# Load semaphores for the input rows in the setup block, and placement of the compression MLP's hidden tiles in the R1 buffer

A Trainium2 kernel in raw Bass, reviewed for correctness before it was run.

## The reference

~~~python
import jax
import jax.numpy as jnp
from jax import lax
import numpy as np
D_MODEL = 1024
BATCH = 1
SEQ = 512
DEPTH = 2
DEC_BATCH = 8
DEC_SEQ = 8
PAST_LEN = 1024
PAGE_SIZE = 128
MIX_WIDTH = D_MODEL
HEAD_DIM = 64
NSA_HEADS = 8
NSA_KV_HEADS = 2
NSA_GROUP = NSA_HEADS // NSA_KV_HEADS
NSA_WIDTH = NSA_HEADS * HEAD_DIM
KV_WIDTH = NSA_KV_HEADS * HEAD_DIM
CMP_STRIDE = 16
CMP_BLOCK = 2 * CMP_STRIDE
CMP_HIDDEN = 4 * HEAD_DIM
SLC_BLOCK = 64
SLC_TOP_N = 16
WINDOW = 512
SLC_QBLK = 64
WIN_QBLK = 128
FORCED_SCORE = 1.0e4
N_KV_SLOTS = 4
HG_WIDTH = MIX_WIDTH - NSA_WIDTH
HG_HEADS = 4
HG_DK = HG_WIDTH // HG_HEADS
HG_DV = HG_DK
HG_CHUNK = 32
D_FF = 4 * D_MODEL
ROPE_THETA = 10000.0
EPS = 1e-6
PROJ_SIZES = [NSA_WIDTH] + [KV_WIDTH] * 6 + [3 * NSA_HEADS] + [HG_WIDTH] * 4
IN_WIDTH = sum(PROJ_SIZES)
kernel_name = 'nsa_hgrn2_parallel_hybrid_step'
def rms_norm(x, g):
    xf = x.astype(jnp.float32)
    y = xf * lax.rsqrt(jnp.mean(xf * xf, axis=-1, keepdims=True) + EPS)
    return (y * g.astype(jnp.float32)).astype(x.dtype)
def rope(x, pos):
    half = HEAD_DIM // 2
    inv_freq = ROPE_THETA ** (-jnp.arange(half, dtype=jnp.float32) / half)
    ang = pos.astype(jnp.float32)[:, None] * inv_freq[None, :]
    cos = jnp.cos(ang)[None, :, None, :]
    sin = jnp.sin(ang)[None, :, None, :]
    xf = x.astype(jnp.float32)
    x1, x2 = xf[..., :half], xf[..., half:]
    return jnp.concatenate([x1 * cos - x2 * sin, x2 * cos + x1 * sin], axis=-1).astype(x.dtype)
def masked_softmax(s, mask):
    s = jnp.where(mask, s.astype(jnp.float32), -jnp.inf)
    m = jnp.max(s, axis=-1, keepdims=True)
    m = jnp.where(jnp.isfinite(m), m, 0.0)
    e = jnp.exp(s - m)
    return e / jnp.maximum(jnp.sum(e, axis=-1, keepdims=True), 1e-30)
def split_proj(p):
    cuts = [int(c) for c in np.cumsum(PROJ_SIZES)[:-1]]
    return jnp.split(p, cuts, axis=-1)
def compress(rows, pos_emb, w1, b1, w2):
    B, L, hk, d = rows.shape
    ch = rows.reshape(B, L // CMP_STRIDE, CMP_STRIDE, hk, d)
    blk = jnp.concatenate([ch[:, :-1], ch[:, 1:]], axis=2) + pos_emb[None, None, :, None, :]
    flat = jnp.moveaxis(blk, 2, 3).reshape(B, -1, hk, CMP_BLOCK * d)
    return jax.nn.gelu(flat @ w1 + b1) @ w2
def window_band(qg, k, v):
    B, T = qg.shape[:2]
    nb = T // WIN_QBLK
    nsh = WINDOW // WIN_QBLK
    def band(a):
        ap = jnp.pad(a, ((0, 0), (WINDOW, 0), (0, 0), (0, 0)))
        ap = ap.reshape(B, nb + nsh, WIN_QBLK, NSA_KV_HEADS, HEAD_DIM)
        return jnp.concatenate([ap[:, j:j + nb] for j in range(nsh + 1)], axis=2)
    kb, vb = band(k), band(v)
    qb = qg.reshape(B, nb, WIN_QBLK, NSA_KV_HEADS, NSA_GROUP, HEAD_DIM)
    q_pos = jnp.arange(T).reshape(nb, WIN_QBLK)
    k_pos = (jnp.arange(nb) * WIN_QBLK - WINDOW)[:, None] + jnp.arange((nsh + 1) * WIN_QBLK)[None, :]
    diff = q_pos[:, :, None] - k_pos[:, None, :]
    mask = (diff >= 0) & (diff < WINDOW) & (k_pos[:, None, :] >= 0)
    s = jnp.einsum('bcqgnd,bcsgd->bcqgns', qb, kb) * (HEAD_DIM ** -0.5)
    p = masked_softmax(s, mask[None, :, :, None, None, :])
    o = jnp.einsum('bcqgns,bcsgd->bcqgnd', p.astype(vb.dtype), vb)
    return o.reshape(B, T, NSA_KV_HEADS, NSA_GROUP, HEAD_DIM)
def window_dense(qg, q_pos, k, v, k_pos):
    s = jnp.einsum('btgnd,bsgd->btgns', qg, k) * (HEAD_DIM ** -0.5)
    diff = q_pos[:, None] - k_pos[None, :]
    mask = (diff >= 0) & (diff < WINDOW)
    p = masked_softmax(s, mask[None, :, None, None, :])
    return jnp.einsum('btgns,bsgd->btgnd', p.astype(v.dtype), v)
def nsa_attention(q, q_rot, q_pos, gates, kv_all, win_k, win_v, win_pos,
                  kn_cmp, cmp_pos, cmp_w1, cmp_b1, cmp_w2):
    B, Tq = q.shape[:2]
    L = kv_all.shape[1]
    Lp = -(-L // SLC_BLOCK) * SLC_BLOCK
    kv_all = jnp.pad(kv_all, ((0, 0), (0, Lp - L), (0, 0), (0, 0), (0, 0)))
    k_cmp, v_cmp, k_slc, v_slc = kv_all[:, :, 0], kv_all[:, :, 1], kv_all[:, :, 2], kv_all[:, :, 3]
    scale = HEAD_DIM ** -0.5
    qg = q.reshape(B, Tq, NSA_KV_HEADS, NSA_GROUP, HEAD_DIM)
    qrg = q_rot.reshape(B, Tq, NSA_KV_HEADS, NSA_GROUP, HEAD_DIM)
    kc = rms_norm(compress(k_cmp, cmp_pos[0], cmp_w1[0], cmp_b1[0], cmp_w2[0]), kn_cmp)
    vc = compress(v_cmp, cmp_pos[1], cmp_w1[1], cmp_b1[1], cmp_w2[1])
    n_cmp = kc.shape[1]
    c_end = jnp.arange(n_cmp) * CMP_STRIDE + CMP_BLOCK - 1
    c_mask = c_end[None, :] <= q_pos[:, None]
    s = jnp.einsum('btgnd,bcgd->btgnc', qg, kc) * scale
    p_cmp = masked_softmax(s, c_mask[None, :, None, None, :])
    o_cmp = jnp.einsum('btgnc,bcgd->btgnd', p_cmp.astype(vc.dtype), vc)
    n_sel = Lp // SLC_BLOCK
    imp = jnp.pad(jnp.sum(p_cmp, axis=3), ((0, 0), (0, 0), (0, 0), (0, 1)))
    imp = jnp.sum(imp.reshape(B, Tq, NSA_KV_HEADS, n_sel, SLC_BLOCK // CMP_STRIDE), axis=-1)
    blk = jnp.arange(n_sel)[None, :]
    cur = (q_pos // SLC_BLOCK)[:, None]
    forced = (blk == 0) | (blk == cur) | (blk == cur - 1)
    visible = blk * SLC_BLOCK <= q_pos[:, None]
    imp = jnp.where(forced[None, :, None, :], FORCED_SCORE, imp)
    imp = jnp.where(visible[None, :, None, :], imp, -jnp.inf)
    n_top = min(SLC_TOP_N, n_sel)
    _, sel = lax.top_k(imp, n_top)
    kb = k_slc.reshape(B, n_sel, SLC_BLOCK, NSA_KV_HEADS, HEAD_DIM).transpose(0, 3, 1, 2, 4)
    vb = v_slc.reshape(B, n_sel, SLC_BLOCK, NSA_KV_HEADS, HEAD_DIM).transpose(0, 3, 1, 2, 4)
    qbs = SLC_QBLK if Tq % SLC_QBLK == 0 else Tq
    nqb = Tq // qbs
    gather = jax.vmap(jax.vmap(lambda a, i: a[i]))
    def slc_block(args):
        qb, ib, pb = args
        ii = ib.transpose(0, 2, 1, 3).reshape(B, NSA_KV_HEADS, qbs * n_top)
        kg = gather(kb, ii).reshape(B, NSA_KV_HEADS, qbs, n_top * SLC_BLOCK, HEAD_DIM)
        vg = gather(vb, ii).reshape(B, NSA_KV_HEADS, qbs, n_top * SLC_BLOCK, HEAD_DIM)
        kpos = (ii[..., None] * SLC_BLOCK + jnp.arange(SLC_BLOCK)).reshape(B, NSA_KV_HEADS, qbs, -1)
        mask = (kpos <= pb[None, None, :, None]).transpose(0, 2, 1, 3)[:, :, :, None, :]
        sc = jnp.einsum('bqgnd,bgqsd->bqgns', qb, kg) * scale
        pr = masked_softmax(sc, mask)
        return jnp.einsum('bqgns,bgqsd->bqgnd', pr.astype(vg.dtype), vg)
    def to_blocks(a):
        return jnp.moveaxis(a.reshape(B, nqb, qbs, *a.shape[2:]), 1, 0)
    o_slc = lax.map(slc_block, (to_blocks(qrg), to_blocks(sel), q_pos.reshape(nqb, qbs)))
    o_slc = jnp.moveaxis(o_slc, 0, 1).reshape(B, Tq, NSA_KV_HEADS, NSA_GROUP, HEAD_DIM)
    if win_pos is None:
        o_win = window_band(qrg, win_k, win_v)
    else:
        o_win = window_dense(qrg, q_pos, win_k, win_v, win_pos)
    shp = (B, Tq, NSA_HEADS, HEAD_DIM)
    o = (o_cmp.reshape(shp) * gates[..., 0:1] + o_slc.reshape(shp) * gates[..., 1:2]
         + o_win.reshape(shp) * gates[..., 2:3])
    return o.reshape(B, Tq, NSA_WIDTH)
def hgrn2(q, f_pre, i, g, lb, s0, out_gain):
    B, T, _ = q.shape
    C = HG_CHUNK if T % HG_CHUNK == 0 else T
    nc = T // C
    def heads(a):
        return a.reshape(B, nc, C, HG_HEADS, HG_DK).transpose(0, 1, 3, 2, 4)
    z = f_pre.astype(jnp.float32)
    lbf = lb.astype(jnp.float32)
    log_f = jnp.logaddexp(jnp.log(lbf), jnp.log1p(-lbf) + jax.nn.log_sigmoid(z))
    key = (1.0 - lbf) * jax.nn.sigmoid(-z)
    qh = heads(jax.nn.silu(q.astype(jnp.float32)))
    kh = heads(key)
    vh = heads(i.astype(jnp.float32))
    b = jnp.cumsum(heads(log_f), axis=3)
    qe = qh * jnp.exp(b)
    ke = kh * jnp.exp(-b)
    causal = jnp.tril(jnp.ones((C, C), dtype=bool))
    a = jnp.where(causal, jnp.einsum('bnhcd,bnhsd->bnhcs', qe, ke), 0.0)
    o_intra = jnp.einsum('bnhcs,bnhse->bnhce', a, vh)
    b_last = b[:, :, :, -1:, :]
    kd = kh * jnp.exp(b_last - b)
    decay = jnp.exp(b_last[:, :, :, 0, :])
    def step(S, inp):
        qe_n, kd_n, v_n, dec_n = inp
        o_n = jnp.einsum('bhcd,bhde->bhce', qe_n, S)
        S = dec_n[..., None] * S + jnp.einsum('bhcd,bhce->bhde', kd_n, v_n)
        return S, o_n
    s_fin, o_inter = lax.scan(step, s0.astype(jnp.float32),
                              (jnp.moveaxis(qe, 1, 0), jnp.moveaxis(kd, 1, 0),
                               jnp.moveaxis(vh, 1, 0), jnp.moveaxis(decay, 1, 0)))
    o = o_intra + jnp.moveaxis(o_inter, 0, 1)
    o = o.transpose(0, 1, 3, 2, 4).reshape(B, T, HG_HEADS, HG_DV)
    o = rms_norm(o, out_gain) * jax.nn.sigmoid(g.astype(jnp.float32)).reshape(B, T, HG_HEADS, HG_DV)
    return o.reshape(B, T, HG_WIDTH).astype(q.dtype), s_fin
def run_trunk(x, pos, nsa_cache, page_table, win_cache, hg_state,
              attn_norm_g, w_in, q_norm_g, k_norm_g, cmp_pos, cmp_w1, cmp_b1, cmp_w2,
              hg_lb_param, hg_norm_g, w_out, mlp_norm_g, w_up, w_down):
    prompt = nsa_cache is None
    B, T, _ = x.shape
    lb_all = jnp.cumsum(jax.nn.softmax(hg_lb_param.astype(jnp.float32), axis=0), axis=0)
    lb_all = lb_all - lb_all[0]
    def kv_heads(a):
        return a.reshape(B, T, NSA_KV_HEADS, HEAD_DIM)
    out_nsa, out_win, out_hg = [], [], []
    for l in range(DEPTH):
        h = rms_norm(x, attn_norm_g[l])
        (q, k_cmp, v_cmp, k_slc, v_slc, k_win, v_win, gate_pre,
         hq, hf, hi, hg) = split_proj(h @ w_in[l])
        q = rms_norm(q.reshape(B, T, NSA_HEADS, HEAD_DIM), q_norm_g[l])
        q_rot = rope(q, pos)
        k_slc = rope(rms_norm(kv_heads(k_slc), k_norm_g[l, 1]), pos)
        k_win = rope(rms_norm(kv_heads(k_win), k_norm_g[l, 2]), pos)
        v_win = kv_heads(v_win)
        nsa_rows = jnp.stack([kv_heads(k_cmp), kv_heads(v_cmp), k_slc, kv_heads(v_slc)], axis=2)
        win_rows = jnp.stack([k_win, v_win], axis=2)
        gates = jax.nn.sigmoid(gate_pre).reshape(B, T, NSA_HEADS, 3)
        if prompt:
            kv_all = nsa_rows
            wk, wv, wpos = k_win, v_win, None
            s0 = jnp.zeros((B, HG_HEADS, HG_DK, HG_DV), jnp.float32)
        else:
            past = nsa_cache[l, page_table].reshape(B, -1, N_KV_SLOTS, NSA_KV_HEADS, HEAD_DIM)
            kv_all = jnp.concatenate([past, nsa_rows], axis=1)
            buf = win_cache[l]
            n_buf = buf.shape[1]
            wk = jnp.concatenate([buf[:, :, 0], k_win], axis=1)
            wv = jnp.concatenate([buf[:, :, 1], v_win], axis=1)
            wpos = jnp.concatenate([pos[0] - n_buf + jnp.arange(n_buf, dtype=pos.dtype), pos])
            s0 = hg_state[l]
        o_nsa = nsa_attention(q, q_rot, pos, gates, kv_all, wk, wv, wpos, k_norm_g[l, 0],
                              cmp_pos[l], cmp_w1[l], cmp_b1[l], cmp_w2[l])
        o_hg, s_fin = hgrn2(hq, hf, hi, hg, lb_all[l], s0, hg_norm_g[l])
        x = x + jnp.concatenate([o_nsa, o_hg], axis=-1) @ w_out[l]
        h2 = rms_norm(x, mlp_norm_g[l])
        x = x + jnp.square(jax.nn.relu(h2 @ w_up[l])) @ w_down[l]
        out_nsa.append(nsa_rows)
        out_win.append(win_rows[:, T - min(WINDOW, T):] if prompt else win_rows)
        out_hg.append(s_fin)
    return x, jnp.stack(out_nsa), jnp.stack(out_win), jnp.stack(out_hg)
def setup_inputs(seed: int = 0) -> dict:
    key = jax.random.key(seed)
    ks = jax.random.split(key, 24)
    n_pages = PAST_LEN // PAGE_SIZE
    n_used = DEC_BATCH * n_pages
    n_pool = n_used + n_used // 4
    win_buf = min(WINDOW, PAST_LEN)
    def nrm(k, shape, scale):
        return scale * jax.random.normal(k, shape, jnp.float32)
    def gain(k, shape):
        return 1.0 + nrm(k, shape, 0.02)
    page_table = jax.random.permutation(ks[5], n_pool)[:n_used].reshape(DEC_BATCH, n_pages).astype(jnp.int32)
    return {
        'x_prompt': nrm(ks[0], (BATCH, SEQ, D_MODEL), 1.0),
        'x_sample': nrm(ks[1], (DEC_BATCH, DEC_SEQ, D_MODEL), 1.0),
        'cache_nsa_kv': nrm(ks[2], (DEPTH, n_pool, PAGE_SIZE, N_KV_SLOTS, NSA_KV_HEADS, HEAD_DIM), 1.0),
        'cache_win_kv': nrm(ks[3], (DEPTH, DEC_BATCH, win_buf, 2, NSA_KV_HEADS, HEAD_DIM), 1.0),
        'state_hgrn': nrm(ks[4], (DEPTH, DEC_BATCH, HG_HEADS, HG_DK, HG_DV), 0.5),
        'page_table': page_table,
        'attn_norm_g': gain(ks[6], (DEPTH, D_MODEL)),
        'w_in': nrm(ks[7], (DEPTH, D_MODEL, IN_WIDTH), D_MODEL ** -0.5),
        'q_norm_g': gain(ks[8], (DEPTH, HEAD_DIM)),
        'k_norm_g': gain(ks[9], (DEPTH, 3, HEAD_DIM)),
        'cmp_pos': nrm(ks[10], (DEPTH, 2, CMP_BLOCK, HEAD_DIM), 0.1),
        'cmp_w1': nrm(ks[11], (DEPTH, 2, CMP_BLOCK * HEAD_DIM, CMP_HIDDEN), (CMP_BLOCK * HEAD_DIM) ** -0.5),
        'cmp_b1': nrm(ks[12], (DEPTH, 2, CMP_HIDDEN), 0.01),
        'cmp_w2': nrm(ks[13], (DEPTH, 2, CMP_HIDDEN, HEAD_DIM), CMP_HIDDEN ** -0.5),
        'hg_lb_param': nrm(ks[14], (DEPTH, HG_WIDTH), 0.1),
        'hg_norm_g': gain(ks[15], (DEPTH, HG_DV)),
        'w_out': nrm(ks[16], (DEPTH, MIX_WIDTH, D_MODEL), MIX_WIDTH ** -0.5),
        'mlp_norm_g': gain(ks[17], (DEPTH, D_MODEL)),
        'w_up': nrm(ks[18], (DEPTH, D_MODEL, D_FF), D_MODEL ** -0.5),
        'w_down': nrm(ks[19], (DEPTH, D_FF, D_MODEL), D_FF ** -0.5),
    }
def reference(x_prompt, x_sample, cache_nsa_kv, cache_win_kv, state_hgrn, page_table,
              attn_norm_g, w_in, q_norm_g, k_norm_g, cmp_pos, cmp_w1, cmp_b1, cmp_w2,
              hg_lb_param, hg_norm_g, w_out, mlp_norm_g, w_up, w_down):
    past_len = page_table.shape[1] * cache_nsa_kv.shape[2]
    pos_prompt = jnp.arange(x_prompt.shape[1], dtype=jnp.int32)
    pos_sample = past_len + jnp.arange(x_sample.shape[1], dtype=jnp.int32)
    y_prompt, p_nsa, p_win, p_hg = run_trunk(
        x_prompt, pos_prompt, None, None, None, None,
        attn_norm_g, w_in, q_norm_g, k_norm_g, cmp_pos, cmp_w1, cmp_b1, cmp_w2,
        hg_lb_param, hg_norm_g, w_out, mlp_norm_g, w_up, w_down)
    y_sample, s_nsa, s_win, s_hg = run_trunk(
        x_sample, pos_sample, cache_nsa_kv, page_table, cache_win_kv, state_hgrn,
        attn_norm_g, w_in, q_norm_g, k_norm_g, cmp_pos, cmp_w1, cmp_b1, cmp_w2,
        hg_lb_param, hg_norm_g, w_out, mlp_norm_g, w_up, w_down)
    return (y_prompt, y_sample, p_nsa, p_win, p_hg, s_nsa, s_win, s_hg)
_drawn_inputs = setup_inputs
def setup_inputs(seed=0):
    import zlib
    import numpy as np
    out = dict(_drawn_inputs(seed))
    spreads = {}
    factors = {'q_norm_g': 8.0, 'k_norm_g': 3.837, 'cmp_b1': 8.0, 'hg_norm_g': 6.23, 'mlp_norm_g': 3.662}
    for name, (base, spread) in spreads.items():
        noise = np.random.default_rng([zlib.crc32(name.encode()), seed]).standard_normal(out[name].shape)
        drawn = base * np.exp(spread * noise) if base else spread * noise
        out[name] = jnp.asarray(drawn.astype(out[name].dtype))
    for name, factor in factors.items():
        out[name] = (out[name] * factor).astype(out[name].dtype)
    return out
~~~

## The kernel before

This version failed with a semaphore race:

~~~text
SemaphoreRace: PE (I-103) waits for semaphore $101 x_loaded >= 16, which can be met by SP (I-53) (incremented it to 16) and also by SP (I-57) (incremented it to 80): on hardware the wait may pass after either.
~~~

Parts that the change does not touch are left out, as marked.

~~~python
from contextlib import ExitStack
import numpy as np
import concourse.bass as bass
from concourse import mybir
F32 = mybir.dt.float32
F32R = mybir.dt.float32r
BF16 = mybir.dt.bfloat16
I32 = mybir.dt.int32
U32 = mybir.dt.uint32
ALU = mybir.AluOpType
ACT = mybir.ActivationFunctionType
AX = mybir.AxisListType.X
P = 128
DM = 1024
KC = DM // P
SEQ = 512
NB = 8
DT = 8
NS = NB * DT
N = SEQ + NS
HALF = N // 2
NT = SEQ // P
TT = NT + 1
DEPTH = 2
HD = 64
NH = 8
NKV = 2
NG = NH // NKV
PAST = 1024
PAGE = 128
NPG = PAST // PAGE
HH = 4
CH = 32
NCK = P // CH
WINB = 512
DFF = 4096
FFC = DFF // P
CST = 16
CHID = 256
NCP = SEQ // CST
NCS = PAST // CST
NCC = NB * NCS
NCALL = NCC + NCP
SLOT = 4096
EPS = 1e-6
NEG = -1e30
C_Q, C_KV, C_WIN, C_HQ, C_HF, C_HI, C_HG, C_END = 0, 512, 1024, 1304, 1816, 2328, 2840, 3352
WINW = C_HQ - C_WIN
CONST_W = {}
def _halved(a):
    return (np.asarray(a, np.float32).view(np.uint32) >> 16).astype(np.uint16).view(np.float32)
def _constants():
# ... lines 53 to 68 left out
    pos = np.concatenate([np.arange(SEQ), PAST + np.tile(np.arange(DT), NB), np.zeros(P - NS)]).astype(np.float32)
    inv = (np.float32(10000.0) ** (-np.arange(HD // 2, dtype=np.float32) / np.float32(HD // 2))).astype(np.float32)
    ang = (pos[:, None] * inv[None]).astype(np.float32).reshape(TT, P, HD // 2).transpose(1, 0, 2)
    put("cos", np.cos(ang.astype(np.float64)))
    put("sin", np.sin(ang.astype(np.float64)))
# ... lines 74 to 88 left out
    put("blkidx", np.tile(np.arange(16), (P, 1)))
    put("batch", (i[:, None] // DT % 4 == np.arange(4)[None]))
    n = np.arange(N)
    put("scan", np.tile(np.where(n < SEQ, n % CH != 0, (n - SEQ) % DT != 0), (P, 1)))
    return np.concatenate(cols, axis=1)
CONSTANTS = _constants()
def rows_of(t):
    return P if t < NT else NS
def build(nc, x_prompt, x_sample, cache_nsa_kv, cache_win_kv, state_hgrn, page_table,
# ... lines 98 to 100 left out
    NPOOL = cache_nsa_kv.shape[1]
    with ExitStack() as ctx:
        def sb(name, cols, dt=F32):
            return ctx.enter_context(nc.sbuf_tensor(name, [P, cols], dt))
        sems = {}
        sem_scope = ctx.enter_context(ExitStack())
        def sem(name):
            if name not in sems:
                sems[name] = sem_scope.enter_context(nc.semaphore(name))
            return sems[name]
        lasting = {}
        def lasting_sem(name):
            if name not in lasting:
                lasting[name] = ctx.enter_context(nc.semaphore(name))
# ... lines 115 to 121 left out
        pages = ctx.enter_context(nc.sbuf_tensor("pages", [1, NB * NPG], I32))
        XT = sb("XT", KC * N)[:, :].rearrange("p (c n) -> p c n", c=KC)
        OT_ = sb("OT", KC * N)
        OT = OT_[:, :].rearrange("p (c n) -> p c n", c=KC)
        rstd = sb("rstd", N)
        rtok = sb("rtok", TT)[:, :]
        par_all = sb("par_all", DEPTH * 40)[:, :].rearrange("p (l c) -> p l c", l=DEPTH)
        par = sb("par", 40)
        eps = sb("epsc", 1)[:, 0:1]
        one = sb("onec", 1)[:, 0:1]
        gain = sb("gain", 3 * HD)
        psum = ctx.enter_context(nc.psum_tensor("bank", [P, 8 * 512], F32))
        bank = [psum[:, i * 512:(i + 1) * 512] for i in range(8)]
        def cutter(tensor, start=0):
            at = [start]
            def cut(n):
                at[0] += n
                assert at[0] <= tensor.shape[1], at
                return tensor[:, at[0] - n:at[0]]
            return cut
        def const(name, rows=P):
            o, w = CONST_W[name]
            return cst[0:rows, o:o + w]
        ident, ones, ones64 = const("ident"), const("ones"), const("ones64")
        ident16, causal16 = const("ident16").bitcast(BF16), const("causal16").bitcast(BF16)
        G_ATTN, G_MLP, G_HG, G_KC, P_B1, P_LBA, P_OM, P_LNOM, P_HB = 0, 8, 16, 17, 18, 22, 26, 30, 34
        def col(i):
            return par[:, i:i + 1]
        def bc(ap, n):
            return ap.unsqueeze(2).to_broadcast([ap.shape[0], ap.shape[1], n])
        GW = 256
        GWX = (C_HQ - C_KV) // 3
        RAW = sb("RAW", 2 * KC * GWX)
        wx = []
        def open_wx():
            scope = ctx.enter_context(ExitStack())
            wx.append((scope, scope.enter_context(nc.sbuf_tensor(f"WX{len(wx)}", [P, 2 * KC * GWX], F32R, side="right"))))
        def wx_half(i, cols):
            return wx[-1][1][:, i * KC * GWX:i * KC * GWX + cols]
        open_wx()
        P_LB, NROW = P_LBA, P_LBA + HH
        def granule_of_projection(l, c, w):
            return w_in[l].rearrange("(c p) n -> p c n", p=P)[:, :, c:c + w]
        W0 = RAW[:, 0:KC * GW].rearrange("p (c n) -> p c n", c=KC)
        def w0_part(i):
            return wx_half(i, KC * GW).rearrange("p (c n) -> p c n", c=KC)
        NG1 = 13
        def load_first_projection(sp, l, i):
            sp.dma_start(RAW[:, i * KC * GWX:i * KC * GWX + KC * GW].rearrange("p (c n) -> p c n", c=KC),
                         granule_of_projection(l, (C_HF, C_HQ)[i], GW)).then_inc(lasting_sem(f"p_w_raw{i}"), 16)
        def first_hi(act, l):
            act.wait_ge(lasting_sem("p_w_raw0"), 16 * (l * ((NG1 + 1) // 2) + 1))
            act.activation(w0_part(0), W0, ACT.Copy).then_inc(sem("w0_hi"), 1)
        def first_lo(eng, chunks):
            eng.wait_ge(sem("w0_hi"), 1)
            eng.tensor_tensor(w0_part(1)[:, chunks], W0[:, chunks], w0_part(0)[:, chunks].bitcast(F32), ALU.subtract)
        setup_scope = ExitStack()
        lbt = setup_scope.enter_context(nc.sbuf_tensor("lbt", [P, 40], F32))
        xin = [setup_scope.enter_context(nc.sbuf_tensor(f"xin{i}", [P, SLOT], F32)) for i in range(2)]
        rows = OT_[0:DEPTH * NROW, 0:P]
        def x_columns(u):
            t = u // 2
            return XT[:, u % 2 * 4:u % 2 * 4 + 4, t * P:(t + 1) * P]
        def exp_ln_tables(act):
            act.preload_act_table_set("natural_log_exp_and_others")
        with nc.Block() as block:
            @block.sync
            def _(sp):
                sp.dma_start(cst[:, 0:2 * P], constants[:, 0:2 * P]).then_inc(sem("ident_loaded"), 16)
                for t in range(NT):
                    sp.dma_start(xin[0][:, t * DM:(t + 1) * DM], x_prompt[0, t * P:(t + 1) * P, :]).then_inc(sem("x_loaded"), 16)
                sp.dma_start(xin[1][0:NS, 0:DM], x_sample.rearrange("b t c -> (b t) c")).then_inc(sem("x_loaded"), 16)
                load_first_projection(sp, 0, 0)
                sp.dma_start(cst[:, 2 * P:], constants[:, 2 * P:]).then_inc(sem("const_loaded"), 16)
                load_first_projection(sp, 0, 1)
                sp.dma_start(pages[:, :], page_table.rearrange("(o a) b -> o (a b)", o=1)).then_inc(sem("pages_loaded"), 16)
                sp.wait_ge(sem("pages_loaded"), 16)
                sp.wait_ge(sem("const_loaded"), 16)
            @block.scalar
            def _(act):
                exp_ln_tables(act)
                for l in range(DEPTH):
                    r = l * NROW
                    for src, w, c0 in ((attn_norm_g[l].rearrange("(c p) -> c p", p=P), KC, G_ATTN),
                                       (mlp_norm_g[l].rearrange("(c p) -> c p", p=P), KC, G_MLP),
                                       (hg_norm_g[l].rearrange("(c p) -> c p", p=P), 1, G_HG),
                                       (cmp_b1[l].rearrange("k (c p) -> (k c) p", p=P), 4, P_B1),
                                       (hg_lb_param[l].rearrange("(c p) -> c p", p=P), HH, P_LB)):
                        act.dma_start(rows[r + c0:r + c0 + w, :], src).then_inc(sem("rows_loaded"), 16)
                    for kv in range(NKV):
                        act.dma_start(rows[r + G_KC:r + G_KC + 1, kv * HD:(kv + 1) * HD], k_norm_g[l, 0:1, :]
                                      ).then_inc(sem("rows_loaded"), 16)
                act.wait_ge(sem("lb_centred"), 1)
                act.activation(lbt[:, 16:24], lbt[:, 16:24], ACT.Exp).then_inc(sem("lb_exp"), 1)
                act.wait_ge(sem("lb_ready"), 1)
                act.activation(lbt[:, 32:40], lbt[:, 32:40], ACT.Ln).then_inc(sem("lb_ln"), 1)
                for u in range(4, 8):
                    act.wait_ge(sem("x_turned"), u + 1)
                    act.activation(x_columns(u), bank[u % 4].rearrange("p (c n) -> p c n", c=4), ACT.Copy)
                first_hi(act, 0)
            @block.gpsimd
            def _(pool):
                first_lo(pool, slice(KC // 2, KC))
            @block.tensor
            def _(pe):
                pe.wait_ge(sem("ident_loaded"), 16)
                def turn_x(t):
                    pe.wait_ge(sem("x_loaded"), 16 * (t + 1))
                    for u in (2 * t, 2 * t + 1):
                        if u >= 4:
                            pe.wait_ge(sem("x_kept"), u - 3)
                        for c in range(4):
                            ins = pe.transpose(bank[u % 4][:, c * P:(c + 1) * P],
                                               xin[0][:, t * DM + (u % 2 * 4 + c) * P:t * DM + (u % 2 * 4 + c + 1) * P], ident)
                        ins.then_inc(sem("x_turned"), 1)
                turn_x(0)
                turn_x(1)
                pe.wait_ge(sem("rows_loaded"), 16 * 7 * DEPTH)
                pe.transpose(bank[5][:, 0:DEPTH * NROW], rows, ident[0:DEPTH * NROW, 0:DEPTH * NROW]
                             ).then_inc(sem("rows_turned"), 1)
                turn_x(2)
                turn_x(3)
                pe.wait_ge(sem("x_loaded"), 16 * TT)
                for c in range(KC):
                    ins = pe.transpose(bank[4][:, c * NS:(c + 1) * NS], xin[1][0:NS, c * P:(c + 1) * P], ident[0:NS, 0:NS])
                ins.then_inc(sem("x_turned"), 1)
            @block.vector
            def _(dve):
                dve.memset(eps, EPS)
                dve.memset(one, 1.0)
                dve.memset(par_all[:, :, P_HB:40], 0.0).then_inc(sem("cleared"), 1)
                for u in range(4):
                    dve.wait_ge(sem("x_turned"), u + 1)
                    dve.tensor_copy(x_columns(u), bank[u % 4].rearrange("p (c n) -> p c n", c=4)).then_inc(sem("x_kept"), 1)
                dve.wait_ge(sem("rows_turned"), 1)
                turned = bank[5][:, 0:DEPTH * NROW].rearrange("p (l c) -> p l c", l=DEPTH)
                dve.tensor_copy(par_all[:, :, 0:P_LB], turned[:, :, 0:P_LB])
                step(dve, dve.tensor_copy(lbt[:, 0:8].rearrange("p (l c) -> p l c", l=DEPTH), turned[:, :, P_LB:NROW]),
                     "dve_done")
                step(dve, dve.tensor_tensor(lbt[:, 8:12], lbt[:, 0:4], lbt[:, 4:8], ALU.max), "dve_done")
                step(dve, dve.tensor_tensor(lbt[:, 16:20], lbt[:, 0:4], lbt[:, 8:12], ALU.subtract), "dve_done")
                step(dve, dve.tensor_tensor(lbt[:, 20:24], lbt[:, 4:8], lbt[:, 8:12], ALU.subtract), "lb_centred")
                dve.wait_ge(sem("lb_exp"), 1)
                step(dve, dve.tensor_tensor(lbt[:, 8:12], lbt[:, 16:20], lbt[:, 20:24], ALU.add), "dve_done")
                step(dve, dve.reciprocal(lbt[:, 12:16], lbt[:, 8:12]), "dve_done")
                step(dve, dve.tensor_tensor(lbt[:, 16:20], lbt[:, 16:20], lbt[:, 12:16], ALU.mult), "dve_done")
                step(dve, dve.tensor_tensor(lbt[:, 20:24], lbt[:, 20:24], lbt[:, 12:16], ALU.mult), "dve_done")
                step(dve, dve.tensor_tensor(lbt[:, 24:28], lbt[:, 16:20], lbt[:, 20:24], ALU.add), "dve_done")
                step(dve, dve.tensor_tensor(lbt[:, 24:28], lbt[:, 24:28], lbt[:, 16:20], ALU.subtract), "dve_done")
                step(dve, dve.tensor_scalar(lbt[:, 28:32], lbt[:, 24:28], -1.0, 1.0, ALU.mult, ALU.add), "dve_done")
                step(dve, dve.tensor_scalar(lbt[:, 32:36], lbt[:, 24:28], 1e-15, None, ALU.max), "dve_done")
                step(dve, dve.tensor_scalar(lbt[:, 36:40], lbt[:, 28:32], 1e-15, None, ALU.max), "lb_ready")
                dve.wait_ge(sem("lb_ln"), 1)
                for src, ln in ((24, 32), (28, 36)):
                    step(dve, dve.tensor_scalar(lbt[:, 8:12], lbt[:, src:src + 4], 1e-15, NEG, ALU.is_lt, ALU.mult),
                         "dve_done")
                    step(dve, dve.tensor_tensor(lbt[:, ln:ln + 4], lbt[:, ln:ln + 4], lbt[:, 8:12], ALU.add), "dve_done")
                dve.tensor_copy(par_all[:, 1, P_LBA:P_LBA + 4], lbt[:, 32:36])
                dve.tensor_copy(par_all[:, 1, P_OM:P_OM + 4], lbt[:, 28:32])
                dve.tensor_copy(par_all[:, 1, P_LNOM:P_LNOM + 4], lbt[:, 36:40])
                dve.memset(par_all[:, 0, P_LBA:P_LBA + 4], NEG)
                dve.memset(par_all[:, 0, P_OM:P_OM + 4], 1.0)
                dve.memset(par_all[:, 0, P_LNOM:P_LNOM + 4], 0.0)
                dve.wait_ge(sem("x_turned"), 2 * NT + 1)
                dve.tensor_copy(XT[:, :, SEQ:N], bank[4][:, :].rearrange("p (c n) -> p c n", c=KC))
                first_lo(dve, slice(0, KC // 2))
        setup_scope.close()
        class Split:
            def __init__(self, scope, name, l, landed, transfers, ready):
                def tile(n, cols, dt):
                    return scope.enter_context(nc.sbuf_tensor(f"{name}{n}_{l}", [P, cols], dt))
                self.name = name
                self.landed, self.transfers = landed, transfers
                self.raw = [RAW[:, i * KC * GWX:(i + 1) * KC * GWX] for i in range(2)]
                self.wh, self.wl = ([wx_half(i, KC * GWX), tile(n, KC * GWX, F32R)]
                                    for i, n in enumerate(("wh1", "wl1")))
                self.ready = ready
                self.ah = tile("ah", KC * N, F32R)[:, :].rearrange("p (c n) -> p c n", c=KC)
                self.al = tile("al", KC * N, F32R)[:, :].rearrange("p (c n) -> p c n", c=KC)
            def granule(self, tiles, i, w):
                return tiles[i % 2][:, 0:KC * w].rearrange("p (c n) -> p c n", c=KC)
        def load_granule(sp, S, i, src):
            if i >= 2 + S.ready:
                sp.wait_ge(sem(S.name + "w_lo"), i - 1 - S.ready)
            sp.dma_start(S.granule(S.raw, i, src.shape[2]), src).then_inc(S.landed[i % 2], 16)
        def split_hi(act, S, i, w, used):
            act.wait_ge(S.landed[i % 2], 16 * S.transfers(i))
            if i >= 2:
# ... lines 310 to 362 left out
        def norm_logs(act, name):
            act.wait_ge(sem(name + "_summed"), 1)
            for s in range(2):
                ins = act.activation(rstd[:, halves(s)], bank[s][:, 0:HALF], ACT.Ln, bias=eps, scale=1.0 / DM)
            step(act, ins, "act_done")
        def clear_semaphores():
# ... lines 369 to 380 left out
        def layer(l):
            R1_N, R2_N = 18392, 8960
            mix_scope = ExitStack()
            R1 = mix_scope.enter_context(nc.sbuf_tensor(f"R1_{l}", [P, R1_N], F32))
            cut = cutter(R1)
            kvw_tok = cut(TT * (512 + WINW)).rearrange("p (t c) -> p t c", t=TT)
            kv_tok = kvw_tok[:, :, 0:512]
            win_tok = kvw_tok[:, :, 512:512 + WINW]
            R_HI = TT * 512 + TT * WINW
            hi_tok = cut(TT * 512).rearrange("p (t c) -> p t c", t=TT)
            q_tok = cut(TT * 512).rearrange("p (t c) -> p t c", t=TT)
            R_HG = R_HI + 2 * TT * 512
            hq = cut(HH * N).rearrange("p (h n) -> p h n", h=HH)
# ... lines 394 to 399 left out
            FT = [hf, hq, hg]
            TOK = ([(q_tok, C_Q + j * GW, GW, j) for j in range(2)] + [(kvw_tok, C_KV + j * GWX, GWX, j) for j in range(3)]
# ... lines 402 to 406 left out
            NF = NG1F * 4
            NTOK = len(TOK) * TT
            HACT = 16
            PB = 6
            def units_before(i):
                return 4 * i if i <= NG1F else NF + TT * (i - NG1F)
            proj_scope = ExitStack()
            cut = cutter(proj_scope.enter_context(nc.sbuf_tensor(f"qk_{l}", [P, 316], F32)))
# ... lines 415 to 423 left out
            def rotate(eng, done, dst, src, ab, t, nh):
                F = HD // 2
# ... lines 426 to 432 left out
            with nc.Block() as block:
# ... lines 434 to 442 left out
                def _(pool):
                    for i, (c, w) in enumerate(G1):
                        if i:
                            split_lo(pool, S1, i, w)
                        if i == 10:
                            pool.wait_ge(sem("gain_loaded"), 48)
                            pool.wait_ge(sem("q_rstd"), 2)
                            for t in range(TT):
                                scaled(pool, "pool_done", q_tok[:, t], q_tok[:, t], qkr[:, t * NH:(t + 1) * NH], NH, 0)
                @block.tensor
                def _(pe):
                    first_products(pe, bank[2:6], S1, 0, GW, "n1_out", lambda c: c + 1)
                    pe.wait_ge(sem("n1_added"), KC - 1)
                    for t in range(TT):
                        tok = slice(t * P, (t + 1) * P) if t < NT else slice(N - P, N)
                        pe.matmul(bank[0][:, HALF + t:HALF + t + 1], rstd[:, tok], ones[:, 0:1], start=True, stop=True)
# ... lines 459 to 466 left out
                    for n in range(NTOK):
                        u = NF + n
                        i, t = NG1F + n // TT, n % TT
                        w = G1[i][1]
                        pe.wait_ge(sem("p_w_lo"), i)
# ... lines 472 to 481 left out
                def _(act):
# ... lines 483 to 489 left out
                    act.activation(rstd[:, :], rstd[:, :], ACT.Exp, scale=-0.5).then_inc(sem("n1_rstd"), 1)
                    step(act, act.activation(rtok, bank[0][:, HALF:HALF + TT], ACT.Ln, bias=eps, scale=1.0 / DM), "act_done")
                    step(act, act.activation(rtok, rtok, ACT.Exp, scale=-0.5), "act_done")
                    def next_hi(i):
# ... lines 494 to 502 left out
                    def keep_tokens(n):
                        i, t = n // TT, n % TT
                        u = NF + n
                        dst, _, w, j = TOK[i]
# ... lines 507 to 520 left out
                        ins.then_inc(sem("proj_kept"), 1)
                        if t == TT - 1:
                            next_hi(NG1F + i)
                        b = i - 3
                        if dst is kvw_tok and b >= 0:
# ... lines 526 to 530 left out
                            step(act, ins, "act_done")
                        if t == TT - 1 and (dst is q_tok and j == 1 or dst is kvw_tok and b >= 0):
                            x, name = (qkr[:, 0:40], "q_rstd") if dst is q_tok else (qkr[:, 40 + 10 * b:50 + 10 * b], "k_rstd")
                            act.wait_ge(sem("proj_kept"), u + 1)
# ... lines 535 to 591 left out
                def _(dve):
# ... lines 593 to 653 left out
                    for b in range(2):
                        dve.wait_ge(sem("k_rstd"), 2 * b + 2)
                        for t in range(TT):
                            r0 = 40 + 10 * b + t * NKV
                            scaled(dve, "dve_done", kn, ktok[b][:, t], qkr[:, r0:r0 + NKV], NKV, 1 + b)
                            rotate(dve, "dve_done", ktok[b][:, t], kn, rot, t, NKV)
            proj_scope.close()
            R2 = mix_scope.enter_context(nc.sbuf_tensor(f"R2_{l}", [P, R2_N], F32))
            HT_ = mix_scope.enter_context(nc.sbuf_tensor(f"HT_{l}", [P, KC * N], F32))
            wx[-1][0].close()
            W1 = [RAW[:, 0:SLOT], mix_scope.enter_context(nc.sbuf_tensor(f"W1_{l}", [P, SLOT], F32, side="right"))]
            NST = 2 * NCK
            cut = cutter(R2)
            S0 = cut(HH * NB * P).rearrange("p (h b e) -> p h b e", h=HH, b=NB)
            SR = cut(HH * NST * P).rearrange("p (h n e) -> p h n e", h=HH, n=NST)
            kds = cut(HH * P)[0:NS].rearrange("p (h e) -> p h e", h=HH)
            aTs = cut(HH * NS)[0:NS].rearrange("p (h n) -> p h n", h=HH)
            cut = cutter(HT_, TT * 512)
            aTm = [cut(HH * P).rearrange("p (h n) -> p h n", h=HH) for _ in range(2)]
            kdt, on = (cut(HH * P).rearrange("p (h e) -> p h e", h=HH) for _ in range(2))
            cut = cutter(OT_)
            VmS = cut(HH * 4 * P)[0:NS].rearrange("p (h j e) -> p h j e", h=HH, j=4)
            rot_a = cut(NH * HD // 2)
            cut = cutter(rstd)
            s_out = [cut(P) for _ in range(2)]
            hg_sum, s_sum, rot_b = cut(HH * NT), cut(2), cut(NH * HD // 2)
            s_junk = RAW[:, SLOT:SLOT + P]
            QR = HT_[:, 0:TT * 512].rearrange("p (t c) -> p t c", t=TT)
            SAMPLES = (2, 4)
            PROMPT = (0, 1, 3, 5)
            def tokens_of(t):
                return slice(t * P, t * P + rows_of(t))
            with nc.Block() as block:
# ... lines 687 to 910 left out
                    def finish_samples():
                        dve.wait_ge(sem("hg_out_turned"), 3)
                        dve.scalar_tensor_tensor(OT[:, HH:KC, SEQ:N], bank[3][:, 0:HH * NS].rearrange("p (h n) -> p h n", h=HH),
                                                 col(G_HG), hg[:, :, SEQ:N], ALU.mult, ALU.mult).then_inc(sem("hg_finished"), 1)
                    def finish(t):
                        dve.wait_ge(sem("hg_out_turned"), t + 1 + (t >= 2))
                        c = tokens_of(t)
                        dve.scalar_tensor_tensor(OT[:, HH:KC, c], bank[3].rearrange("p (h n) -> p h n", h=HH), col(G_HG),
                                                 hg[:, :, c], ALU.mult, ALU.mult).then_inc(sem("hg_finished"), 1)
                    masked(0)
                    sample_masked()
                    states(0)
                    masked(1)
                    states(1)
                    select_samples(0)
                    masked(2)
                    sample_states(0)
                    finish(0)
                    states(2)
                    select_samples(1)
                    masked(3)
                    finish(1)
                    sample_states(1)
                    finish_samples()
                    states(3)
                    finish(2)
                    finish(3)
                @block.gpsimd
                def _(pool):
                    for h in range(HH):
                        pool.tensor_tensor(VmS[:, h], hi_tok[0:NS, NT, h * P:(h + 1) * P].unsqueeze(1).to_broadcast([NS, 4, P]),
                                           bc(const("batch", NS), P), ALU.mult).then_inc(sem("hg_apart"), 1)
                    for t in range(TT):
                        rotate(pool, "pool_done", QR[:, t], q_tok[:, t], (rot_a, rot_b), t, NH)
            OTN = OT[:, 0:NG, :]
            cut = cutter(R1, R_HG)
            QN = cut(NG * N).rearrange("p (g n) -> p g n", g=NG)
            QT = cut(NG * N).rearrange("p (g n) -> p g n", g=NG)
            KT = cut(2 * N).rearrange("p (b n) -> p b n", b=2)
            gate = cut(TT * 24).rearrange("p (t c) -> p t c", t=TT)
            R_ATT = R_HG + (2 * NG + 2) * N + TT * 24
            probsT = [cut(2 * 512) for _ in range(2)]
            nmax, rsum, rinv = cut(64), cut(64), cut(64)
            cut = cutter(R2, 4096)
            probs = [cut(2 * 512) for _ in range(4)]
            SCALE = HD ** -0.5
            vtok = [kv_tok[:, :, 384:512], win_tok[:, :, 128:256]]
            TURNS = [(k, t) for t in range(TT) for k in range(3)]
            AU = [(t, b, g) for t in range(NT - 1, -1, -1) for b in range(2) for g in range(NG)]
            NA = len(AU)
            LAG = 3
            def turn_views(k, t):
                r = rows_of(t)
                n = NG if k < 2 else 2
                dst = (QN, QT, KT)[k][:, :, t * P:t * P + r]
                return r, n, dst
            def kept_before(n, parity):
                return (n + 1 - parity) // 2
            NEXT = NCP + 2
            WIDE = P + NEXT
            raw = [t.rearrange("p (r k c) -> p r k c", r=CST, k=2) for t in (HT_[:, 0:4096], R2[:, 0:4096])]
            cut = cutter(R2, 4096)
            FT = [cut(NKV * 8 * WIDE)]
            cut = cutter(R1)
            FT.append(cut(NKV * 8 * WIDE))
            GH = [cut(4 * WIDE) for _ in range(2)]
            cut = cutter(rstd)
            ksq = cut(NCALL)
            cut = cutter(R1, R_HI + TT * 512)
            KCT, VCT = cut(NCALL), cut(NCALL)
            VC = cut(4 * P).rearrange("p (a c) -> p a c", a=4)
            VB = cut(NKV * 256).rearrange("p (v c) -> p v c", v=NKV)
            cut = cutter(R1, R_ATT)
            cx, cu = ([cut(4 * WIDE) for _ in range(2)] for _ in range(2))
            W2 = hi_tok.rearrange("p t c -> p (t c)")[:, 0:1024].rearrange("p (k v h c) -> p k v h c", k=2, v=NKV, h=2)
            G_A, G_B = (2 / np.pi) ** 0.5, 0.044715 * (2 / np.pi) ** 0.5
            def load_chunks(sp, p):
                for j in range(16):
                    pg = sp.value_load(pages[0:1, 16 * p + j:16 * p + j + 1], min_val=0, max_val=NPOOL - 1)
                    sp.dma_start(raw[p % 2][8 * j:8 * j + 8].rearrange("p r k c -> p r (k c)"),
                                 cache_nsa_kv[bass.ds(l, 1), bass.ds(pg, 1), :, 0:2].rearrange(
                                     "o q (c r) k v d -> (o q c) r (k v d)", r=CST)
                                 ).then_inc(sem(f"raw_loaded{p % 2}"), 16)
            with nc.Block() as block:
                @block.sync
                def _(sp):
                    sp.wait_ge(sem("s_hg_stored"), 16 * HH)
                    for k in range(2):
                        for v in range(NKV):
                            sp.dma_start(raw[1][NCP:NEXT, :, k, v * HD:(v + 1) * HD],
                                         cmp_pos[bass.ds(l, 1), k].rearrange("o (c r) d -> (o c) r d", r=CST)
                                         ).then_inc(sem("raw_loaded1"), 16)
                    sp.wait_ge(sem("w2_cleared"), 1)
                    for k in range(2):
                        for v in range(NKV):
                            sp.dma_start(W2[:, k, v, :, v * HD:(v + 1) * HD],
                                         cmp_w2[bass.ds(l, 1), k].rearrange("o (h p) d -> p (o h) d", p=P)
                                         ).then_inc(sem("w2_loaded"), 16)
                    sp.wait_ge(sem("nsa_stored"), 16)
                    sp.dma_start(raw[1][0:NCP].rearrange("p r k c -> p r (k c)"),
                                 p_nsa[bass.ds(l, 1), 0, :, 0:2].rearrange("o (c r) k v d -> (o c) r (k v d)", r=CST)
                                 ).then_inc(sem("raw_loaded1"), 16)
                    sp.wait_ge(sem("turned"), len(TURNS))
                    load_chunks(sp, 0)
                    sp.wait_ge(sem("rows_stored"), 48)
                @block.gpsimd
                def _(pool):
                    pool.memset(W2, 0.0).then_inc(sem("w2_cleared"), 1)
                    pool.wait_ge(sem("gate_made"), 1)
                    for n in range(NA):
                        t, b, g = AU[n]
                        w = (t + 1) * P
                        pool.wait_ge(sem("rsum_inverted"), n + 1)
                        for v in range(NKV):
                            x = probs[n % 4][:, v * 512:v * 512 + w]
                            c = 3 * (v * NG + g) + 1 + b
                            pool.tensor_scalar(x, x, rinv[:, 2 * n + v:2 * n + v + 1], gate[:, t, c:c + 1], ALU.mult, ALU.mult
                                               ).then_inc(sem("probs_scaled"), 1)
                @block.tensor
                def _(pe):
                    for u, (k, t) in enumerate(TURNS):
                        r, n, dst = turn_views(k, t)
                        if u >= 4:
                            pe.wait_ge(sem(f"turn_kept{u % 2}"), (u - 4) // 2 + 1)
                        for g in range(n):
                            src = (q_tok, QR)[k][0:r, t, g * P:(g + 1) * P] if k < 2 else ktok[g][0:r, t, :]
                            ins = pe.transpose(bank[u % 4][:, g * r:(g + 1) * r], src, ident[0:r, 0:r])
                        ins.then_inc(sem("turned"), 1)
                    for i in range(2):
                        pe.wait_ge(sem(f"turn_kept{i}"), kept_before(len(TURNS), i))
                    def scores(n):
# ... lines 1042 to 1146 left out
            CU = [(p, k) for p in range(4) for k in range(2)]
# ... lines 1148 to 1328 left out
            NP_ = NB // 2
            cut = cutter(HT_)
            QD = cut(2 * NB * NS).rearrange("p (k b r) -> p k b r", k=2, b=NB)
            oA = cut(NP_ * HD).rearrange("p (a d) -> p a d", a=NP_)
# ... lines 1333 to 1341 left out
            srs = cut(64)
            cut = cutter(R1, R_ATT)
            cs = [cut(256) for _ in range(2)]
            csT = [cut(256) for _ in range(2)]
            cm = [cut(256) for _ in range(2)]
            sBD = cut(NP_ * P).rearrange("p (a c) -> p a c", a=NP_)
            KD = cut(NKV * NCP)
            ssT = cut(NP_ * P).rearrange("p (a r) -> p a r", a=NP_)
            NC = NCS - 1
            RING = 7
            slots = ([(R2, 0, R2, 2048), (R2, 3072, R2, 5120), (R2, 6144, W1[0], 3072), (W1[0], 0, W1[0], 2048)]
                     + [(R1, 0, R1, 2048), (R1, R_HG, R1, R_HG + 2048), (HT_, KC * N - 2048, R1, R_HG + 3072)])
            pastKV = [s[:, o:o + NPG * 256].rearrange("p (j c) -> p j c", j=NPG) for s, o, _, _ in slots]
            winKV = [s[:, o:o + 4 * 256].rearrange("p (j c) -> p j c", j=4) for _, _, s, o in slots]
# ... lines 1356 to 1367 left out
            with nc.Block() as block:
# ... lines 1369 to 1448 left out
                def _(dve):
# ... lines 1450 to 1543 left out
                    add_branch(3)
            cut = cutter(R1, R_ATT)
            Sb = [cut(1664) for _ in range(2)]
            cut = cutter(R1, R_HI + TT * 512)
            PT = cut(14 * P).rearrange("p (j r) -> p j r", j=14)
            NSLC = PAST + NS
            KEY_BANKS = (1, 6, 7, 0)
            def load_out_granule(sp, dst, g, landed):
                cols = slice(g * GW, (g + 1) * GW)
                for v in range(NKV):
                    sp.dma_start(dst[v * HD:(v + 1) * HD, 0:NG, :], w_out[l, v * NG * HD:(v + 1) * NG * HD, cols].rearrange(
                        "(g d) n -> d g n", d=HD)).then_inc(landed, 16)
                sp.dma_start(dst[:, NG:KC, :], w_out[l, NH * HD:DM, cols].rearrange("(c p) n -> p c n", p=P)
                             ).then_inc(landed, 16)
            PARTS = [j * P for j in range(8)] + [NSLC + j * P for j in range(4)]
# ... lines 1559 to 1715 left out
            UH, UL = (mlp_scope.enter_context(nc.sbuf_tensor(n, [P, KC * N], F32R))[:, :].rearrange("p (c n) -> p c n", c=KC)
                      for n in (f"UH_{l}", f"UL_{l}"))
            sq2_ = mlp_scope.enter_context(nc.sbuf_tensor(f"sq2_{l}", [P, 4 * N], F32))
# ... lines 1719 to 1725 left out
            NOUT = 16
            FQ = DFF // 4
            RANK = [sum(U7[x][0] == U7[u][0] or (U7[u][0] != "up" and U7[x][0] != "up") for x in range(u + 1))
# ... lines 1729 to 1861 left out
        YU = [(t, q) for t in range(TT) for q in range(2)]
        xout = [ctx.enter_context(nc.sbuf_tensor(f"xout{i}", [P, SLOT], F32)) for i in range(2)]
        Y = [xout[0][:, :].rearrange("p (t c) -> p t c", t=NT), xout[1][:, 0:DM].rearrange("p (t c) -> p t c", t=1)]
        with nc.Block() as block:
# ... lines 1866 to 1882 left out
            def _(sp):
                for t in range(NT):
                    sp.wait_ge(sem("y_kept"), 2 * t + 2)
                    sp.dma_start(y_prompt[0, t * P:(t + 1) * P, :], Y[0][:, t]).then_inc(sem("y_stored"), 16)
                sp.wait_ge(sem("y_kept"), 2 * TT)
                sp.dma_start(y_sample.rearrange("b t c -> (b t) c"), Y[1][0:NS, 0]).then_inc(sem("y_stored"), 16)
                sp.wait_ge(sem("y_stored"), 16 * TT)
_INS = ['x_prompt', 'x_sample', 'cache_nsa_kv', 'cache_win_kv', 'state_hgrn', 'page_table', 'attn_norm_g', 'w_in',
        'q_norm_g', 'k_norm_g', 'cmp_pos', 'cmp_w1', 'cmp_b1', 'cmp_w2', 'hg_lb_param', 'hg_norm_g', 'w_out',
        'mlp_norm_g', 'w_up', 'w_down']
_OUTS = [(1, SEQ, DM), (NB, DT, DM), (DEPTH, 1, SEQ, 4, NKV, HD), (DEPTH, 1, SEQ, 2, NKV, HD),
         (DEPTH, 1, HH, P, P), (DEPTH, NB, DT, 4, NKV, HD), (DEPTH, NB, DT, 2, NKV, HD), (DEPTH, NB, HH, P, P)]
def kernel(**inputs):
# ... lines 1896 to 1899 left out
    for name in _INS + ['constants']:
        a = CONSTANTS if name == 'constants' else np.ascontiguousarray(inputs[name])
        arrays[f"in_{name}"] = a
        args.append(nc.dram_tensor(f"in_{name}", a.shape, mybir.dt.from_np(a.dtype), kind="ExternalInput").ap())
    for i, shape in enumerate(_OUTS):
        args.append(nc.dram_tensor(f"out_{i}", shape, F32, kind="ExternalOutput").ap())
# ... lines 1906 to 1909 left out
~~~

## The change

The setup block loads the four prompt tiles and the sample rows with five transfers. Each transfer now increments its own semaphore, so the tensor engine can begin transposing a tile as soon as that tile has landed. The two hidden-activation tiles `GH` of the compression MLP move out of the token-row area at the start of `R1` into the unused tail of `hi_tok`, behind `W2`. That leaves the token rows of the sample batch in place for the later decode attention.

~~~diff
--- before.py
+++ after.py
@@ -188,10 +188,10 @@
             @block.sync
             def _(sp):
                 sp.dma_start(cst[:, 0:2 * P], constants[:, 0:2 * P]).then_inc(sem("ident_loaded"), 16)
                 for t in range(NT):
-                    sp.dma_start(xin[0][:, t * DM:(t + 1) * DM], x_prompt[0, t * P:(t + 1) * P, :]).then_inc(sem("x_loaded"), 16)
-                sp.dma_start(xin[1][0:NS, 0:DM], x_sample.rearrange("b t c -> (b t) c")).then_inc(sem("x_loaded"), 16)
+                    sp.dma_start(xin[0][:, t * DM:(t + 1) * DM], x_prompt[0, t * P:(t + 1) * P, :]).then_inc(sem(f"x_loaded{t}"), 16)
+                sp.dma_start(xin[1][0:NS, 0:DM], x_sample.rearrange("b t c -> (b t) c")).then_inc(sem(f"x_loaded{NT}"), 16)
                 load_first_projection(sp, 0, 0)
                 sp.dma_start(cst[:, 2 * P:], constants[:, 2 * P:]).then_inc(sem("const_loaded"), 16)
                 load_first_projection(sp, 0, 1)
                 sp.dma_start(pages[:, :], page_table.rearrange("(o a) b -> o (a b)", o=1)).then_inc(sem("pages_loaded"), 16)
@@ -225,9 +225,9 @@
             @block.tensor
             def _(pe):
                 pe.wait_ge(sem("ident_loaded"), 16)
                 def turn_x(t):
-                    pe.wait_ge(sem("x_loaded"), 16 * (t + 1))
+                    pe.wait_ge(sem(f"x_loaded{t}"), 16)
                     for u in (2 * t, 2 * t + 1):
                         if u >= 4:
                             pe.wait_ge(sem("x_kept"), u - 3)
                         for c in range(4):
@@ -240,9 +240,9 @@
                 pe.transpose(bank[5][:, 0:DEPTH * NROW], rows, ident[0:DEPTH * NROW, 0:DEPTH * NROW]
                              ).then_inc(sem("rows_turned"), 1)
                 turn_x(2)
                 turn_x(3)
-                pe.wait_ge(sem("x_loaded"), 16 * TT)
+                pe.wait_ge(sem(f"x_loaded{NT}"), 16)
                 for c in range(KC):
                     ins = pe.transpose(bank[4][:, c * NS:(c + 1) * NS], xin[1][0:NS, c * P:(c + 1) * P], ident[0:NS, 0:NS])
                 ins.then_inc(sem("x_turned"), 1)
             @block.vector
@@ -972,8 +972,9 @@
             cut = cutter(R2, 4096)
             FT = [cut(NKV * 8 * WIDE)]
             cut = cutter(R1)
             FT.append(cut(NKV * 8 * WIDE))
+            cut = cutter(R1, R_HI + 1024)
             GH = [cut(4 * WIDE) for _ in range(2)]
             cut = cutter(rstd)
             ksq = cut(NCALL)
             cut = cutter(R1, R_HI + TT * 512)
~~~

## The check

The check is the build for the chip, then a run in the instruction-level simulator with its race detector on. The run must end, and the outputs must be finite and agree with the reference within bounds. The ways it can end:

A. it passes
B. a data race: two accesses to the same memory (SBUF, PSUM or DRAM) that nothing orders, a PSUM bank conflict among them
C. a semaphore race: a wait that different increments can meet, or an increment or clear that is not ordered with a wait and can change what the wait sees
D. deadlock or hang: instructions wait on each other for ever, whether the build finds the cycle, the simulator stops, or the run times out
E. NaN or inf turns up in an output or on the way
F. wrong values: finite, but they differ from the reference by more than the check allows
G. a read of memory that was never written or still holds another tile's data, or an access out of bounds
H. the build refuses the kernel: no space, an operand or instruction that the hardware rules do not allow, or a check of the builder such as low-precision accumulation
I. the chip stops the program with an error

## The review, before the run

**Input loads.** Five SP transfers fill `xin[0]` (4 x 1024 = 4096 columns, equal to `SLOT`) and `xin[1][0:NS, 0:DM]`. They used to share one counter, so `x_loaded >= 16` could be met by any of them. The Trainium skill's DMA page asks for one semaphore per in-flight slot for this reason.
- Now `x_loaded0` to `x_loaded4` each receive exactly one increment of 16.
- `turn_x(t)` waits for `x_loaded{t}` at 16, and the sample transposes wait for `x_loaded{NT}` at 16. Names and indices match for t = 0..3 and NT = 4.
- Every visible use of the old name was replaced.

**Other setup counters.**
- `rows_loaded` has 7 increments per layer times 2, which is 14, and the wait is `16 * 7 * DEPTH` = 224. Only the full total meets it.
- `x_turned` is raised only by PE, 8 + 1 times. DVE waits for 1..4 and 9, ACT for 5..8.
- `x_kept` is raised 4 times by DVE. PE waits for 1..4 before u = 4..7 rewrite banks 0..3. Banks 4 and 5 are separate.
- `p_w_raw0` is raised once here and waited for at 16. `w0_hi` orders both `first_lo` halves.

**Semaphore supply.** Four more names are taken. The chip has 256 and the earlier report shows `x_loaded` at 101, so the supply above that is finite. The peak count and `clear_semaphores` are not visible. This is a small build risk.

**Placement of `GH`.**
- `NEXT` = 34, `WIDE` = 162, and one `GH` tile is 4 x 162 = 648 columns.
- `FT[1]` takes `R1` 0..2592. The old `GH` followed at 2592..3888.
- `kvw_tok` has rows of 512 + 280 = 792 columns, so the sample row t = 4 occupies 3168..3960. Its value columns are 3552..3680 and 3808..3936.
- The decode slot at the start of `R1` stops at 3072, below that row, which suggests that it is still read in decode. The old `GH` would have overwritten it; the new one does not.

New range: `R_HI` = 3960, so `GH` occupies 4984..6280.
- `W2` is `hi_tok` columns 0..1024, or 3960..4984, and ends exactly where `GH` begins.
- `KCT` starts at `R_HI + TT * 512` = 6520. `KCT`, `VCT`, `VC` and `VB` end at 8632, below `R_HG` = 9080.
- `cx` and `cu` run from 14960 to 17552, inside 18392.
- The decode slots in `R1` use 0..3072 and from `R_HG` up, so a prefetch into them misses `GH`.
- The visible reads of `hi_tok` are in the HGRN block (`VmS`), which closes before the attention and compression blocks. The visible DMAs into `hi_tok` reach only `W2`.

The extra `cut = cutter(...)` resets the cursor only for `GH`, since the next line sets `cut = cutter(rstd)`. `FT[1]` keeps its address.

**Reuse around it.**
- The loads into `raw[1]` wait for `s_hg_stored` at 64, and the read-back of `p_nsa` waits for `nsa_stored`.
- The load into `raw[0]` waits for all of `turned`.
- `rows_stored` at 48 keeps the block open until the three stores finish, so `FT[1]` cannot overwrite rows still being stored.

**Dtypes and numerics.** `GH` stays an F32 view of the same width in the same tensor. No arithmetic changes.

**Least trusted place.** The compression block's body is left out. An unseen scratch tile in the `hi_tok` tail would race with `GH`. Since the earlier run stopped in the setup block, that report says nothing about later waits, such as the `raw_loaded` counts shared by 4, 1 and 16 transfers. The visible increments suit waits on full totals, and nothing visible contradicts that.

Chances: A 0.66, B 0.08, C 0.10, D 0.02, E 0.01, F 0.07, G 0.02, H 0.03, I 0.01.

Forecast: A

## The result

The version passed the check. It also gave the right result on a Trainium2 chip.

## Why

The earlier run decides the first half. It stopped because the wait for `x_loaded >= 16` could be met by I-53, which raised the counter to 16, or by I-57, which raised it to 80. Five SP transfers shared one counter, and a partial total does not say which transfer has landed. The DMA page of the Trainium skill explains this: each of up to 16 engines posts its own increment, so early completions of a later transfer can fill the count.

**Input rows.** Each transfer now owns a counter. The load is `.then_inc(sem(f"x_loaded{t}"), 16)` and the reader is `pe.wait_ge(sem(f"x_loaded{t}"), 16)`, for t = 0..3. The sample rows use `x_loaded{NT}` on both sides. Each counter gets one increment of 16 and is waited for at 16, so only one transfer can meet each wait. Leaving any wait at `16 * (t + 1)` on a new name would have asked for up to 64 from a counter that stops at 16. Leaving the sample wait at `16 * TT` would have asked for 80.

**Full totals may still share.** `rows_loaded` receives 7 increments per layer and is waited for at `16 * 7 * DEPTH`, 224. Only all 14 transfers together reach that, so no split of the counter was needed.

**Banks in the setup block.** PE rewrites banks 0 to 3 for u = 4..7 behind `pe.wait_ge(sem("x_kept"), u - 3)`, which DVE raises once per copied bank. Banks 4 and 5 hold the sample and parameter transposes and are not shared with these.

**The hidden tiles.** `cut = cutter(R1, R_HI + 1024)` starts `GH` at 3960 + 1024 = 4984. Two tiles of 4 x 162 = 648 columns end at 6280. `W2` covers 3960..4984, since it is the first 1024 columns of `hi_tok`. `KCT` starts at `R_HI + TT * 512`, 6520. The three ranges are therefore disjoint, with `GH` touching the end of `W2`. A start above 2664 and below `R_HI + 1024` would have put hidden activations over the second-layer weights; a start just above 5224 would have run into `KCT`.

The old cursor followed `FT[1]`, which ends at 2592, so `GH` took 2592..3888. That covers part of the sample row of `kvw_tok`, 3168..3960, including its value columns 3552..3680. The decode slots in `R1` use 0..3072 and from `R_HG` up, which fits a row that is meant to survive. The read of that row in decode lies in lines left out. No run with the new semaphores and the old `GH` address is shown, so no run here shows that the old place gave wrong values.

**Later counters.** `raw_loaded1` is raised by groups of 4 and 1 transfers in the printed code, and `load_chunks` would raise it by 16 transfers for an odd `p`; those calls and the waits are left out. The pass shows that the detector found no ambiguous wait there, but the lines that ensure it cannot be quoted.

## On a chip

This version also gave the right result on a Trainium2 chip, so the usual gap is closed for that run. The DMA page of the skill says that a DMA's engines finish independently and that only the full count of 16 means all data landed; one right chip run does not show every order.

## The review in hindsight

The forecast of A was right. Two steps decided it. The first matched increments with waits name by name: "`x_loaded0` to `x_loaded4` each receive exactly one increment of 16." That removed every second way of meeting the reported wait. The second worked the new address out in columns, 4984..6280 between `W2` and `KCT`, instead of trusting the move.

The review also saw that the earlier report stopped in the setup block and so cleared nothing later. It kept the left-out compression body as the least trusted place, which the result now settles for this run. Its remark that the sample row "is still read in decode" was marked as a suggestion, and it remains one: no run isolates the old placement.

## What to carry to other kernels

When several DMAs are in flight, give each one its own semaphore if a reader waits for a part of them; where one counter stays shared among those in flight together, check that nothing short of the full total of its transfers up to and including them can meet a wait for them. When a counter is split, check every increment and every wait by name and value, because an old running total left in a wait may never be reached. When a scratch tile moves inside a hand-cut buffer, write out its start and end beside every neighbour that is live at the same time. A race report may name only the first fault met, so the code behind it still needs its own check.
